# A change to a kernel

A Trainium2 kernel in Tile for eight cores. Each change is traced through the code before it is run; then its result is given, and at the end why.

## The inputs

From the reference program:

~~~python
D_MODEL = 1024
BATCH = 1
SEQ = 512
DEPTH = 1
CHUNK = 64
N_META = 16
LEAD = CHUNK - N_META
Q_BLOCK = 128
FOX_HEADS = 8
FOX_HEAD_DIM = 64
FOX_WIDTH = FOX_HEADS * FOX_HEAD_DIM
GDN_HEADS = 8
GDN_KEY_DIM = 128
GDN_VAL_DIM = 128
GDN_K_WIDTH = GDN_HEADS * GDN_KEY_DIM
GDN_V_WIDTH = GDN_HEADS * GDN_VAL_DIM
GDN_CONV_CH = 2 * GDN_K_WIDTH + GDN_V_WIDTH
CONV_WIDTH = 4
D_FF = ((8 * D_MODEL + 3 * 256 - 1) // (3 * 256)) * 256
IN_SPLIT_SIZES = (FOX_WIDTH, FOX_WIDTH, FOX_WIDTH, FOX_HEADS,
                  GDN_K_WIDTH, GDN_K_WIDTH, GDN_V_WIDTH,
                  GDN_HEADS, GDN_HEADS, GDN_V_WIDTH,
                  D_MODEL, D_MODEL)
IN_WIDTH = sum(IN_SPLIT_SIZES)
ALPHA = (2.0 * DEPTH) ** 0.25
BETA = (8.0 * DEPTH) ** -0.25
LN_EPS = 1e-5
NORM_EPS = 1e-6
kernel_name = 'hybrid_fox_gdn_deepnorm_block'
_drawn_inputs = setup_float32
def setup_float32(seed: int = 0) -> dict:
    key = jax.random.key(0)
    ks = jax.random.split(key, 20)
    def nrm(k, shape, scale):
        return jax.random.normal(k, shape, jnp.float32) * scale
    dt = jnp.exp(jax.random.uniform(ks[8], (DEPTH, GDN_HEADS), jnp.float32,
                                    minval=float(np.log(1e-3)), maxval=float(np.log(1e-1))))
    return {
        'x': nrm(ks[0], (BATCH, SEQ, D_MODEL), 1.0),
        'meta_tokens': nrm(ks[1], (N_META, D_MODEL), 1.0),
        'ln_in_g': 1.0 + nrm(ks[2], (D_MODEL,), 0.02),
        'ln_in_b': nrm(ks[3], (D_MODEL,), 0.02),
        'w_in': nrm(ks[4], (DEPTH, D_MODEL, IN_WIDTH), D_MODEL ** -0.5),
        'b_f': 3.0 + nrm(ks[5], (DEPTH, FOX_HEADS), 0.1),
        'conv_w': nrm(ks[6], (DEPTH, CONV_WIDTH, GDN_CONV_CH), CONV_WIDTH ** -0.5),
        'a_log': jnp.log(jax.random.uniform(ks[7], (DEPTH, GDN_HEADS), jnp.float32, minval=1.0, maxval=16.0)),
        'dt_bias': dt + jnp.log(-jnp.expm1(-dt)),
        'gdn_norm_w': 1.0 + nrm(ks[9], (DEPTH, GDN_VAL_DIM), 0.02),
        'w_out_a': nrm(ks[10], (DEPTH, FOX_WIDTH, D_MODEL), FOX_WIDTH ** -0.5),
        'w_out_b': nrm(ks[11], (DEPTH, GDN_V_WIDTH, D_MODEL), GDN_V_WIDTH ** -0.5),
        'w_o': nrm(ks[12], (DEPTH, D_MODEL, D_MODEL), D_MODEL ** -0.5 * BETA),
        'ln1_g': 1.0 + nrm(ks[13], (DEPTH, D_MODEL), 0.02),
        'ln1_b': nrm(ks[14], (DEPTH, D_MODEL), 0.02),
        'w_gate': nrm(ks[15], (DEPTH, D_MODEL, D_FF), D_MODEL ** -0.5),
        'w_up': nrm(ks[16], (DEPTH, D_MODEL, D_FF), D_MODEL ** -0.5),
        'w_down': nrm(ks[17], (DEPTH, D_FF, D_MODEL), D_FF ** -0.5 * BETA),
        'ln2_g': 1.0 + nrm(ks[18], (DEPTH, D_MODEL), 0.02),
        'ln2_b': nrm(ks[19], (DEPTH, D_MODEL), 0.02),
    }
def setup_float32(seed=0):
    import zlib
    import numpy as np
    out = dict(_drawn_inputs(seed))
    spreads = {}
    factors = {'b_f': 64.0,
     'gdn_norm_w': 24.609,
     'ln1_b': 2.744,
     'ln2_g': 24.606,
     'ln2_b': 24.093,
     'w_out_a': 5.759}
    for name, (base, spread) in spreads.items():
        noise = np.random.default_rng([zlib.crc32(name.encode()), seed]).standard_normal(out[name].shape)
        drawn = base * np.exp(spread * noise) if base else spread * noise
        out[name] = __import__('jax').numpy.asarray(drawn.astype(out[name].dtype))
    for name, factor in factors.items():
        out[name] = (out[name] * factor).astype(out[name].dtype)
    return out
def setup_inputs():
    return {k: jnp.asarray(v).astype(jnp.bfloat16) for k, v in setup_float32(0).items()}
~~~

## The kernel

This version passes the check below.

~~~python
import numpy as np
import ml_dtypes
import concourse.bass as bass
from concourse import mybir
BF = mybir.dt.bfloat16
F32 = mybir.dt.float32
AF = mybir.ActivationFunctionType
OP = mybir.AluOpType
AX = mybir.AxisListType
ALPHA = 2.0 ** 0.25
LN_EPS = 1e-5
NORM_EPS = 1e-6
LN2 = float(np.log(2.0))
D = 1024
DFF = 2816
COL = dict(qa=0, ka=512, va=1024, fa=1536, gb=1544, ab=4616, bb=4624, zb=4632, ga=5656, gbt=6680)
GROUPS = [(0, 3, 112, 384), (3, 5, 384, 640)]
FB = [(0, 128), (128, 128), (256, 96)]
C8 = ("core_a", "core_b", "hbm")
def input_shard_spec():
    return {"w_gate": (None, None, C8), "w_up": (None, None, C8), "w_down": (None, C8, None)}
def _consts():
    p = np.arange(128)
    ident = np.eye(128)
    lstrict = (p[:, None] > p[None, :]).astype(np.float64)
    j = p[:, None]
    i = p[None, :]
    m_d = ((i > j) & (i // 16 == j // 16)).astype(np.float64)
    m_o = ((i > j) & (i // 16 != j // 16)).astype(np.float64)
    neg = np.where(i > j, -1e30, 0.0)
    ones = np.ones((128, 128))
    uext = (p[:, None] <= np.arange(640)[None, :]).astype(np.float64)
    return np.concatenate([ident, lstrict, m_d, m_o, neg, ones, uext], axis=1)
def kernel(tc, ins, outs):
    nc = tc.nc
    out = outs[0]
    G8 = [list(range(8))]
    v, s, pe, gp, sy = nc.vector, nc.scalar, nc.tensor, nc.gpsimd, nc.sync
    w_in = ins["w_in"][0]
    cst_np = _consts()
    cst_d = nc.inline_tensor(cst_np.astype(ml_dtypes.bfloat16), name="cst_d")
    a2 = np.kron(np.ones((2, 2)), np.eye(64)) / 2
    a4 = np.kron(np.ones((4, 4)), np.eye(32)) / 4
    avg_np = np.concatenate([a2, a4], axis=1)
    avg_d = nc.inline_tensor(avg_np.astype(np.float32), name="avg_d")
    import contextlib
    es = contextlib.ExitStack()
    with es:
        cp = es.enter_context(tc.tile_pool(name="cp", bufs=1))
        sp = es.enter_context(tc.tile_pool(name="sp", bufs=1))
        pp = es.enter_context(tc.tile_pool(name="pp", bufs=2, space=bass.MemoryType.PSUM))
        pb = es.enter_context(tc.tile_pool(name="pb", bufs=1, space=bass.MemoryType.PSUM))
        def S(name, shape, dt=BF, bufs=None, tag=None):
            return sp.tile(shape, dt, name=name, tag=tag or name, **({} if bufs is None else dict(bufs=bufs)))
        def PS(shape, dt=F32, q="M"):
            return pp.tile(shape, dt, name="ps" + q, tag=q, bufs=1 if q in "MG" else 2)
        xt = [S(f"x{c}", [128, 1024]) for c in range(5)]
        cst = cp.tile([128, cst_np.shape[1]], BF, name="cst")
        hnT = S("hnT", [128, 8, 640])
        nhalf = cp.tile([128, 8], F32, name="nhalf")
        idpad = cp.tile([128, 512], BF, name="idpad")
        v.memset(idpad[:, 128:512], 0.0)
        v.memset(xt[0][96:112, :], 0.0)
        v.memset(nhalf[:], -0.5)
        epsc = cp.tile([128, 3], F32, name="epsc")
        v.memset(epsc[:], 0.0)
        v.memset(epsc[:, 1:2], LN_EPS / ALPHA ** 2)
        v.memset(hnT[:, :, 0:112], 0.0)
        def loadx(eng, c):
            eng.dma_start(out=xt[c][:], in_=ins["x"][0, 128 * (c - 1):128 * c, :])
        s.dma_start(out=xt[0][112:128, :], in_=ins["meta_tokens"][:, :])
        loadx(sy, 1)
        s.dma_start(out=cst[:, 0:128], in_=cst_d[:, 0:128])
        loadx(sy, 2)
        loadx(s, 3)
        loadx(sy, 4)
        dummy = S("dummy", [128, 1], F32)
        s.activation(out=dummy[:], in_=nhalf[:, 0:1], func=AF.Exp)
        cv = [S(f"cv{jj}", [128, 640]) for jj in range(3)]
        qT = S("qT", [128, 640])
        kT = S("kT", [128, 640])
        P2 = [S(f"P{n}", [128, 640]) for n in range(2)]
        rows = cp.tile([28, 128], BF, name="rows")
        gp.memset(qT[64:128, :], 0.0)
        gp.memset(kT[64:128, :], 0.0)
        for n, nm in enumerate(("ln_in_g", "ln_in_b")):
            gp.dma_start(out=rows[8 * n:8 * n + 8, :], in_=ins[nm][:].rearrange("(k p) -> k p", p=128))
        for t in cv + P2:
            gp.memset(t[:, 0:112], 0.0)
        ident = cst[:, 0:128]
        gp.tensor_copy(out=idpad[:, 0:128], in_=ident)
        lstrict = cst[:, 128:256]
        m_d = cst[:, 256:384]
        m_o = cst[:, 384:512]
        negm = cst[:, 512:640]
        ones = cst[:, 640:768]
        uext = cst[:, 768:1408]
        def warm(n, after=None, w=384):
            pw = pb.tile([128, 1024], F32, name="pw", tag="big")
            with tc.issue_after(after) if after is not None else contextlib.nullcontext():
                for _ in range(n):
                    r = pe.matmul(pw[:, 0:w], idpad[:, 128:256], idpad[:, 128:128 + w], start=True, stop=True)
            return r.ins
        pid_sy = sy.partition_id()
        for jj in range(3):
            sy.dma_start(out=rows[16 + 4 * jj:20 + 4 * jj, :],
                         in_=ins["conv_w"][0, :, 1024 * jj:1024 * jj + 1024][:, bass.ds(pid_sy * 128, 128)])
        wfab = cp.tile([128, 8, 3], BF, name="wfab")
        par = cp.tile([128, 3], BF, name="par")
        wqkv = cp.tile([128, 8, 384], BF, name="wqkv")
        def wslice(col, width, pid):
            return w_in[:, COL[col]:COL[col] + 8 * width][:, bass.ds(pid * width, width)].rearrange("(k p) c -> p k c", p=128)
        def load_qkv(jj):
            sy.dma_start(out=wqkv[:, :, 128 * jj:128 * jj + 128],
                         in_=w_in[:, 1544 + 1024 * jj:2568 + 1024 * jj][:, bass.ds(pid_sy * 128, 128)].rearrange("(k p) c -> p k c", p=128))
        load_qkv(1)
        for n, nm in enumerate(("fa", "ab", "bb")):
            sy.dma_start(out=wfab[:, :, n:n + 1],
                         in_=w_in[:, COL[nm]:COL[nm] + 8][:, bass.ds(pid_sy, 1)].rearrange("(k p) c -> p k c", p=128))
        for n, nm in enumerate(("b_f", "dt_bias", "a_log")):
            sy.dma_start(out=par[:, n:n + 1], in_=ins[nm][:, bass.ds(pid_sy, 1)].partition_broadcast(128).rearrange("p a b -> p (a b)"))
        load_qkv(2)
        load_qkv(0)
        sy.dma_start(out=cst[:, 128:768], in_=cst_d[:, 128:768])
        sy.dma_start(out=cst[:, 768:1408], in_=cst_d[:, 768:1408])
        wvz = cp.tile([128, 8, 192], BF, name="wvz")
        sy.dma_start(out=wvz[:, :, 64:192], in_=wslice("zb", 128, pid_sy))
        sy.dma_start(out=wvz[:, :, 0:64], in_=wslice("va", 64, pid_sy))
        wqk = cp.tile([128, 8, 128], BF, name="wqk")
        sy.dma_start(out=wqk[:, :, 0:64], in_=wslice("qa", 64, pid_sy))
        sy.dma_start(out=wqk[:, :, 64:128], in_=wslice("ka", 64, pid_sy))
        gnw = cp.tile([128, 128], BF, name="gnw")
        sy.dma_start(out=gnw[:], in_=ins["gdn_norm_w"][0:1, :].partition_broadcast(128).rearrange("p a b -> p (a b)"))
        def wchunk(nm, view, shape, tag=None, bufs=1):
            t = cp.tile([128] + list(shape), BF, name="w_" + nm, tag=tag or "w_" + nm, bufs=bufs)
            sy.dma_start(out=t[:], in_=view)
            return t
        def rowsw(ap, r0, n):
            return ap[r0:r0 + n * 128, :].rearrange("(k p) c -> p k c", p=128)
        def gate_chunk(n):
            return wchunk(f"g{n}", w_in[:, COL["ga"] + 512 * n:COL["ga"] + 512 * n + 512].rearrange("(k p) c -> p k c", p=128), (8, 512), tag="wgate", bufs=2)
        wgate = [gate_chunk(0), gate_chunk(1)]
        woa = wchunk("oa", rowsw(ins["w_out_a"][0], 0, 4), (4, 1024))
        wob = cp.tile([128, 8, 1024], BF, name="wob", tag="wob")
        for n in range(2):
            sy.dma_start(out=wob[:, 4 * n:4 * n + 4, :], in_=rowsw(ins["w_out_b"][0], 512 * n, 4))
        wo = [wchunk(f"o{n}", rowsw(ins["w_o"][0], 512 * n, 4), (4, 1024)) for n in range(2)]
        wgu = cp.tile([128, 8, 704], BF, name="wgu")
        sy.dma_start(out=wgu[:, :, 0:352], in_=ins["w_gate"][0].rearrange("(k p) c -> p k c", p=128))
        sy.dma_start(out=wgu[:, :, 352:704], in_=ins["w_up"][0].rearrange("(k p) c -> p k c", p=128))
        wd = cp.tile([128, 3, 1024], BF, name="wd")
        sy.dma_start(out=wd[:, 0:2, :], in_=ins["w_down"][0][0:256, :].rearrange("(k p) c -> p k c", p=128))
        sy.dma_start(out=wd[0:96, 2, :], in_=ins["w_down"][0][256:352, :])
        ln1g = cp.tile([128, 512], BF, name="ln1g")
        for h in range(2):
            sy.dma_start(out=ln1g[64 * h:64 * h + 64, :],
                         in_=ins["ln1_g"][0:1, 512 * h:512 * h + 512].partition_broadcast(64).rearrange("p a b -> p (a b)"))
        b1row = cp.tile([1, 1024], BF, name="b1row")
        sy.dma_start(out=b1row[:], in_=ins["ln1_b"][0:1, :])
        avg = cp.tile([128, 256], F32, name="avg")
        sy.dma_start(out=avg[:], in_=avg_d[:, :])
        ln2g = cp.tile([128, 256], BF, name="ln2g")
        ln2b = cp.tile([128, 256], BF, name="ln2b")
        for t, nm in ((ln2g, "ln2_g"), (ln2b, "ln2_b")):
            for h in range(4):
                sy.dma_start(out=t[32 * h:32 * h + 32, :],
                             in_=ins[nm][0:1, 256 * h:256 * h + 256].partition_broadcast(32).rearrange("p a b -> p (a b)"))
        wgate += [gate_chunk(2), gate_chunk(3)]
        mvs = [S(f"mv{c}", [128, 5], F32) for c in range(5)]
        def stats(c):
            r0 = 96 if c == 0 else 0
            m = mvs[c][r0:128, :]
            x = xt[c][r0:128, :]
            if c in (0, 4):
                junk = S("junk", [128, 1024], tag="sg0")
                s.activation(out=junk[r0:128, :], in_=x, func=AF.Copy, scale=-1.0 / 1024.0, accum_out=m[:, 4:5])
                s.activation(out=junk[r0:128, :], in_=x, func=AF.Square, bias=m[:, 4:5], accum_out=m[:, 1:2])
                return
            st = S(f"st{c}", [128, 2, 6], F32)
            for hh in range(2):
                v.bn_stats(out=st[r0:128, hh, :], in_=x[:, 512 * hh:512 * hh + 512])
            v.bn_aggr(out=m[:, 0:2], in_=st[r0:128].rearrange("p a b -> p (a b)"))
            v.tensor_scalar(out=m[:, 2:3], in0=m[:, 1:2], scalar1=LN_EPS, scalar2=None, op0=OP.add)
            return gp.tensor_tensor(out=m[:, 3:4], in0=m[:, 2:3], in1=nhalf[:, 0:1], op=OP.pow)
        def norm(c):
            r0 = 96 if c == 0 else 0
            m = mvs[c][r0:128, :]
            x = xt[c][r0:128, :]
            if c in (0, 4):
                v.tensor_scalar(out=x, in0=x, scalar1=m[:, 4:5], scalar2=m[:, 3:4], op0=OP.add, op1=OP.mult)
            else:
                v.tensor_scalar(out=x, in0=x, scalar1=m[:, 0:1], scalar2=m[:, 3:4], op0=OP.subtract, op1=OP.mult)
        def to_feature_major(gi, k):
            t0, t1, c0, c1 = GROUPS[gi]
            pst = PS([128, 384], BF, q="BMBG"[k % 4])
            for c in range(t0, t1):
                r0 = 96 if c == 0 else 0
                pe.transpose(pst[:, 128 * (c - t0) + r0:128 * (c - t0) + 128], xt[c][r0:128, 128 * k:128 * k + 128], ident[r0:128, r0:128])
            src = pst[:, c0 - 128 * t0:c1 - 128 * t0]
            if k in ((0, 2, 3, 5, 6), (1, 4, 7))[gi]:
                s.activation(out=hnT[:, k, c0:c1], in_=src, func=AF.Identity, scale=rc[:, k:k + 1], bias=rc[:, 8 + k:9 + k])
            else:
                v.tensor_scalar(out=hnT[:, k, c0:c1], in0=src, scalar1=rc[:, k:k + 1], scalar2=rc[:, 8 + k:9 + k], op0=OP.mult, op1=OP.add)
        ET = mybir.EngineType
        rc = cp.tile([128, 28], F32, name="rc")
        diag = [[cp.tile([128, 128], BF, name=f"dg{jj}{i}") for i in range(4)] for jj in range(3)]
        def dg(jj, i):
            return gp.tensor_scalar(out=diag[jj][i][:], in0=ident, scalar1=rc[:, 16 + 4 * jj + i:17 + 4 * jj + i], scalar2=None, op0=OP.mult)
        def stats_tail(c):
            r0 = 96 if c == 0 else 0
            m = mvs[c][r0:128, :]
            v.tensor_scalar(out=m[:, 2:3], in0=m[:, 1:2], scalar1=1.0 / 1024.0, scalar2=LN_EPS, op0=OP.mult, op1=OP.add)
            gp.tensor_tensor(out=m[:, 3:4], in0=m[:, 2:3], in1=nhalf[r0:128, 0:1], op=OP.pow)
        parf = cp.tile([128, 3], F32, name="parf")
        nea = cp.tile([128, 1], F32, name="nea")
        sc = S("sc", [128, 2, 5], F32)
        sa = S("sa", [128, 2, 5], F32)
        y0 = S("y0", [128, 2, 5], F32)
        ey = S("ey", [128, 2, 5], F32)
        dn = S("dn", [128, 2, 5], F32)
        hi = S("hi", [128, 2, 5])
        lo = S("lo", [128, 2, 5], F32)
        hif = S("hif", [128, 5], F32)
        lob = S("lob", [128, 2, 5])
        bet = S("bet", [128, 5], F32)
        hold = {}
        psf = [None, None]
        def fab(gi):
            t0, t1 = GROUPS[gi][0:2]
            psf[gi] = PS([128, 3, 3], q="AM"[gi])
            for c in range(t0, t1):
                for k in range(8):
                    pe.matmul(psf[gi][:, c - t0, :], hnT[:, k, 128 * c:128 * c + 128], wfab[:, k, :], start=(k == 0), stop=(k == 7))
        def softplus(gi):
            t0, t1 = GROUPS[gi][0:2]
            g = slice(t0, t1)
            p = psf[gi][:, 0:t1 - t0, :]
            sa_, sc_, y_, e_, d_ = [t[:, :, g] for t in (sa, sc, y0, ey, dn)]
            v.tensor_scalar(out=sc[:, 0, g], in0=p[:, :, 0], scalar1=parf[:, 0:1], scalar2=-1.0, op0=OP.add, op1=OP.mult)
            yield
            v.tensor_scalar(out=sc[:, 1, g], in0=p[:, :, 1], scalar1=parf[:, 1:2], scalar2=None, op0=OP.add)
            yield
            v.scalar_tensor_tensor(out=sa_, in0=sc_, scalar=-1.0, in1=sc_, op0=OP.mult, op1=OP.min)
            s.activation(out=sa_, in_=sa_, func=AF.Exp)
            s.activation(out=bet[:, g], in_=p[:, :, 2], func=AF.Tanh, scale=0.5)
            yield
            v.tensor_scalar(out=y_, in0=sa_, scalar1=LN2 - 1.0, scalar2=1.0, op0=OP.mult, op1=OP.add)
            yield
            v.tensor_scalar(out=bet[:, g], in0=bet[:, g], scalar1=0.5, scalar2=0.5, op0=OP.mult, op1=OP.add)
            v.tensor_tensor(out=y_, in0=y_, in1=sa_, op=OP.mult)
            s.activation(out=e_, in_=y_, func=AF.Exp)
            yield
            v.scalar_tensor_tensor(out=d_, in0=sa_, scalar=1.0, in1=e_, op0=OP.add, op1=OP.add)
            yield
            v.scalar_tensor_tensor(out=e_, in0=sa_, scalar=1.0, in1=e_, op0=OP.add, op1=OP.subtract)
            yield
            v.reciprocal(out=d_, in_=d_)
            yield
            v.tensor_tensor(out=e_, in0=e_, in1=d_, op=OP.mult)
            yield
            v.scalar_tensor_tensor(out=sa_, in0=e_, scalar=2.0, in1=y_, op0=OP.mult, op1=OP.add)
            yield
            v.scalar_tensor_tensor(out=sc_, in0=sc_, scalar=0.0, in1=sa_, op0=OP.max, op1=OP.add)
            yield
            v.tensor_scalar(out=sc[:, 1, g], in0=sc[:, 1, g], scalar1=nea[:], scalar2=None, op0=OP.mult)
            yield
            v.tensor_copy(out=hi[:, :, g], in_=sc_)
            yield
            v.tensor_copy(out=hif[:, g], in_=hi[:, 1, g])
            v.tensor_tensor(out=lo[:, :, g], in0=sc_, in1=hi[:, :, g], op=OP.subtract)
            yield
        vz = S("vz", [128, 5, 192])
        vf = vz[:, :, 0:64]
        zw = S("zw", [128, 5, 128])
        decT = S("decT", [128, 5, 128])
        Ebc = S("Ebc", [128, 5, 128])
        egc = S("egc", [128, 5], F32)
        dm = [S(f"dm{n}", [128, 5, 128]) for n in range(3)]
        bigs = [S(f"big{n}", [128, 4096]) for n in range(4)]
        def part(n, i, w):
            return bigs[n][:, 5 * w * i:5 * w * (i + 1)].rearrange("p (c w) -> p c w", w=w)
        Nd, No, Ld, Lo, X0, N2 = [part(0, i, 128) for i in range(6)]
        L2, N4, L4, L8, X1, X2 = [part(1, i, 128) for i in range(6)]
        X3, Qn, QT, Q2, Q2T, Q4 = [part(2, i, 128) for i in range(6)]
        V0, V1, V2 = [part(3, i, 256) for i in range(3)]
        V3, UW = [S(nm, [128, 5, 256]) for nm in ("V3", "UW")]
        kdec = S("kdec", [128, 5, 128])
        MT = S("MT", [128, 5, 128])
        attnT = S("attnT", [128, 5, 128])
        qdT = S("qdT", [128, 5, 128])
        Qe = S("Qe", [128, 5, 128])
        ssk = S("ssk", [128, 5], F32)
        ssq = S("ssq", [128, 5], F32)
        rk = S("rk", [128, 5], F32)
        irk = S("irk", [128, 5], F32)
        bcol = S("bcol", [128, 5], F32)
        brk = S("brk", [128, 5], F32)
        kdc = S("kdc", [128, 5], F32)
        St = S("St", [128, 5, 128])
        Ya = S("Ya", [128, 4, 64])
        Yb = S("Yb", [128, 4, 128])
        def bc3(m, nt):
            return m.unsqueeze(1).broadcast_to([128, nt, 128])
        def evac(o, i, eng, scale=None):
            if eng == "a":
                s.activation(out=o, in_=i, func=AF.Copy, scale=1.0 if scale is None else scale)
            elif scale is None:
                v.tensor_copy(out=o, in_=i)
            else:
                v.tensor_scalar(out=o, in0=i, scalar1=scale, scalar2=None, op0=OP.mult)
        def delta(gi):
            t0, t1, c0, c1 = GROUPS[gi]
            nt = t1 - t0
            n = c1 - c0
            T = range(t0, t1)
            gl = slice(t0, t1)
            sl = slice(128 * t0, c1)
            c1st = max(t0, 1)
            TT = range(c1st, t1)
            q = "AB"[gi]
            ew = v if gi == 0 else gp
            def conv(jj):
                cb = hold["cb"]
                ps = PS([128, 512], q=q)
                for k in range(8):
                    pe.matmul(ps[:, 0:n], wqkv[:, k, 128 * jj:128 * jj + 128], hnT[:, k, c0:c1], start=(k == 0), stop=(k == 7))
                evac(cb[jj][:, c0:c1], ps[:, 0:n], "a")
                ps2 = PS([128, 512], q=q)
                for sh in range(4):
                    pe.matmul(ps2[:, 0:n], diag[jj][3 - sh][:], cb[jj][:, c0 - sh:c1 - sh], start=(sh == 0), stop=(sh == 3))
                th = S("th" + q, [128, 272], F32, bufs=1)
                s.activation(out=th[:, 0:n], in_=ps2[:, 0:n], func=AF.Tanh, scale=0.5)
                v.scalar_tensor_tensor(out=cv[jj][:, c0:c1], in0=th[:, 0:n], scalar=1.0, in1=ps2[:, 0:n], op0=OP.add, op1=OP.mult)
            def norm2(n_, jj):
                sq = hold["sq"]
                if gi == 0 or jj == 1:
                    s.activation(out=sq[n_][:, sl], in_=cv[jj][:, sl], func=AF.Square)
                else:
                    gp.tensor_tensor(out=sq[n_][:, sl], in0=cv[jj][:, sl], in1=cv[jj][:, sl], op=OP.mult)
                pss = PS([128, 8], q=q)
                for c in T:
                    pe.matmul(pss[:, c - t0:c - t0 + 1], sq[n_][:, 128 * c:128 * c + 128], ones[:, 0:1], start=True, stop=True)
                return pss
            def mm_all(dst, lt, r, eng, tiles=T, scale=None):
                ps = PS([128, len(tiles), 128], q=q)
                for m_, c in enumerate(tiles):
                    pe.matmul(ps[:, m_, :], lt[:, c, :], r[:, c, :], start=True, stop=True)
                evac(dst[:, tiles[0]:tiles[-1] + 1, :], ps[:], eng, scale)
            def mm_add(dst, lt, src):
                ps = PS([128, nt, 128], q=q)
                for c in T:
                    pe.matmul(ps[:, c - t0, :], lt[:, c, :], src[:, c, :], start=True, stop=True)
                v.tensor_tensor(out=dst[:, gl, :], in0=ps[:], in1=src[:, gl, :], op=OP.add)
            def mm_vec(dst, src, lt, tiles, eng="a"):
                tiles = list(tiles)
                for a in range(0, len(tiles), 2):
                    two = tiles[a:a + 2]
                    w = slice(two[0], two[-1] + 1)
                    ps = PS([128, len(two), 256], q=q)
                    for m_, c in enumerate(two):
                        if dst is UW:
                            pe.matmul(ps[:, m_, :], ident, src[:, c, :], start=True, stop=False)
                        pe.matmul(ps[:, m_, :], lt[:, c, :], src[:, c, :], start=(dst is not UW), stop=True)
                    if dst is UW:
                        for m_, c in enumerate(two):
                            evac(UW[:, c, :], ps[:, m_, :], eng, brk[:, c:c + 1])
                    elif dst is V1:
                        evac(dst[:, w, :], ps[:], eng)
                    else:
                        v.tensor_tensor(out=dst[:, w, :], in0=ps[:], in1=src[:, w, :], op=OP.add)
            ps = PS([128, 512], q=q)
            for k in range(8):
                pe.matmul(ps[:, 0:n], wqkv[:, k, 128:256], hnT[:, k, c0:c1], start=(k == 0), stop=(k == 7))
                if k < 7:
                    yield
            if gi == 1:
                yield
            if gi == 0:
                yield
            cb = hold["cb"]
            evac(cb[1][:, c0:c1], ps[:, 0:n], "a")
            ps2 = PS([128, 512], q=q)
            for sh in range(4):
                hold["conv"] = pe.matmul(ps2[:, 0:n], diag[1][3 - sh][:], cb[1][:, c0 - sh:c1 - sh], start=(sh == 0), stop=(sh == 3))
            if gi == 0:
                yield
            th = S("th" + q, [128, 272], F32, bufs=1)
            s.activation(out=th[:, 0:n], in_=ps2[:, 0:n], func=AF.Tanh, scale=0.5)
            yield
            hold["stt"] = v.scalar_tensor_tensor(out=cv[1][:, c0:c1], in0=th[:, 0:n], scalar=1.0, in1=ps2[:, 0:n], op0=OP.add, op1=OP.mult)
            yield
            pss = norm2(0, 1)
            yield
            v.tensor_scalar(out=ssk[:, gl], in0=pss[:, 0:nt], scalar1=4 * NORM_EPS, scalar2=None, op0=OP.add)
            yield
            v.reciprocal(out=bcol[:, gl], in_=ssk[:, gl])
            yield
            v.tensor_tensor(out=bcol[:, gl], in0=bcol[:, gl], in1=bet[:, gl], op=OP.mult)
            gp.tensor_tensor(out=rk[:, gl], in0=ssk[:, gl], in1=nhalf[:, gl], op=OP.pow)
            yield
            gm = [[S(f"gm{a}{c}", [128, 128]) for a in range(2)] for c in T]
            psd = PS([128, nt, 128], q=q)
            for c in T:
                g2 = gm[c - t0]
                v.tensor_scalar(out=g2[0][:], in0=uext[:, 0:128], scalar1=hif[:, c:c + 1], scalar2=None, op0=OP.mult)
                v.tensor_scalar(out=g2[1][:], in0=uext[:, 0:128], scalar1=lo[:, 1, c:c + 1], scalar2=None, op0=OP.mult)
                for a in range(2):
                    pe.matmul(psd[:, c - t0, :], lstrict, g2[a][:], start=(a == 0), stop=(a == 1))
                yield
            s.activation(out=decT[:, gl, :], in_=psd[:], func=AF.Exp)
            psk = PS([128, nt, 128], q=q)
            for c in T:
                kc = cv[1][:, 128 * c:128 * c + 128]
                pe.matmul(psk[:, c - t0, :], kc, kc, start=True, stop=True)
            yield
            for c in T:
                v.scalar_tensor_tensor(out=dm[0][:, c, :], in0=psk[:, c - t0, :], scalar=bcol[:, c:c + 1], in1=decT[:, c, :], op0=OP.mult, op1=OP.mult)
            v.tensor_tensor(out=Nd[:, gl, :], in0=dm[0][:, gl, :], in1=bc3(m_d, nt), op=OP.mult)
            gp.tensor_tensor(out=No[:, c1st:t1, :], in0=dm[0][:, c1st:t1, :], in1=bc3(m_o, t1 - c1st), op=OP.mult)
            yield
            psl = PS([128, nt, 256], BF, q=q)
            for c in T:
                pe.transpose(psl[:, c - t0, 0:128], Nd[:, c, :], ident)
            evac(Ld[:, gl, :], psl[:, :, 0:128], "a")
            v.tensor_tensor(out=X0[:, gl, :], in0=bc3(ident, nt), in1=Nd[:, gl, :], op=OP.subtract)
            yield
            mm_all(N2, Ld, Nd, "a")
            mm_all(L2, Nd, Ld, "d")
            yield
            conv(2)
            yield
            mm_all(L4, N2, L2, "a")
            mm_add(X1, L2, X0)
            mm_all(N4, L2, N2, "a")
            yield
            psl = PS([128, nt, 128], BF, q=q)
            for c in TT:
                pe.transpose(psl[:, c - t0, :], No[:, c, :], ident)
            evac(Lo[:, c1st:t1, :], psl[:, c1st - t0:nt, :], "d")
            mm_add(X2, L4, X1)
            mm_all(L8, N4, L4, "a")
            yield
            psg = PS([128, 8], q=q)
            for c in T:
                for a in range(2):
                    pe.matmul(psg[:, c - t0:c - t0 + 1], gm[c - t0][a][:], ones[:, 0:1], start=(a == 0), stop=(a == 1))
            s.activation(out=egc[:, gl], in_=psg[:, 0:nt], func=AF.Exp)
            pst = PS([128, nt, 256], BF, q=q)
            for c in T:
                pe.transpose(pst[:, c - t0, 0:128], cv[2][:, 128 * c:128 * c + 128], ident)
                pe.transpose(pst[:, c - t0, 128:256], cv[1][:, 128 * c:128 * c + 128], ident)
            mm_add(X3, L8, X2)
            for c in T:
                s.activation(out=V0[:, c, 0:128], in_=pst[:, c - t0, 0:128], func=AF.Copy, scale=irk[:, c:c + 1])
                s.activation(out=V0[:, c, 128:256], in_=pst[:, c - t0, 128:256], func=AF.Copy, scale=egc[:, c:c + 1])
                v.tensor_scalar(out=kdec[:, c, :], in0=pst[:, c - t0, 128:256], scalar1=kdc[:, c:c + 1], scalar2=None, op0=OP.mult)
            yield
            mm_all(Qn, Lo, X3, "a", TT, -1.0)
            mm_all(QT, X3, Lo, "d", TT, -1.0)
            mm_vec(V1, V0, X3, T)
            if t0 == 0:
                gp.tensor_scalar(out=UW[:, 0, :], in0=V1[:, 0, :], scalar1=brk[:, 0:1], scalar2=None, op0=OP.mult)
            yield
            mm_all(Q2, QT, Qn, "a", TT)
            mm_vec(V2, V1, Qn, TT)
            mm_all(Q2T, Qn, QT, "a", TT)
            yield
            mm_vec(V3, V2, Q2, TT)
            mm_all(Q4, Q2T, Q2, "a", TT)
            yield
            conv(0)
            yield
            mm_vec(UW, V3, Q4, TT)
            yield
            gp.tensor_tensor(out=dm[2][:, gl, :], in0=decT[:, gl, :], in1=bc3(uext[:, 0:128], nt), op=OP.mult)
            psq = PS([128, nt, 128], q=q)
            for c in TT:
                pe.matmul(psq[:, c - t0, :], cv[1][:, 128 * c:128 * c + 128], cv[0][:, 128 * c:128 * c + 128], start=True, stop=True)
            for c in TT:
                v.scalar_tensor_tensor(out=attnT[:, c, :], in0=psq[:, c - t0, :], scalar=rk[:, c:c + 1], in1=dm[2][:, c, :], op0=OP.mult, op1=OP.mult)
            pse = PS([128, nt, 128], q=q)
            for c in T:
                for a in range(2):
                    pe.matmul(pse[:, c - t0, :], ones, gm[c - t0][a][:], start=(a == 0), stop=(a == 1))
            s.activation(out=Ebc[:, gl, :], in_=pse[:], func=AF.Exp)
            gp.tensor_tensor(out=qdT[:, c1st:t1, :], in0=cv[0][:, 128 * c1st:c1].rearrange("p (c t) -> p c t", t=128), in1=Ebc[:, c1st:t1, :], op=OP.mult)
            pss = norm2(1, 0)
            v.tensor_scalar(out=ssq[:, gl], in0=pss[:, 0:nt], scalar1=128.0 * NORM_EPS, scalar2=512.0 * NORM_EPS * NORM_EPS, op0=OP.mult, op1=OP.add)
        with tc.manual_schedule(engines={ET.DVE, ET.Activation, ET.Pool, ET.PE}):
            warm(20)
            psr = PS([128, 28], BF)
            pe.transpose(psr[:, 0:28], rows[:], ident[0:28, 0:28])
            warm(5)
            stats(0)
            stats(1)
            stats(2)
            stats(4)
            v.tensor_copy(out=rc[:], in_=psr[:, 0:28])
            norm(1)
            stats_tail(0)
            norm(2)
            norm(0)
            dg(1, 0)
            stats(3)
            stats_tail(4)
            for i in range(1, 4):
                last_p = dg(1, i)
            dA, dB = delta(0), delta(1)
            warm(8)
            def adv(g, n=1):
                for _ in range(n):
                    next(g)
            for k in range(8):
                to_feature_major(0, k)
                if k < 2:
                    warm(1, w=256)
                if k == 1:
                    norm(3)
                    norm(4)
                if k > 1:
                    next(dA)
            v.tensor_copy(out=parf[:], in_=par[:])
            cA, cB = softplus(0), softplus(1)
            for k in range(8):
                to_feature_major(1, k)
                if k < 2:
                    next(dA)
                if k == 4:
                    fab(0)
                    s.activation(out=nea[:], in_=parf[:, 2:3], func=AF.Exp)
                    v.tensor_scalar(out=nea[:], in0=nea[:], scalar1=-1.0, scalar2=None, op0=OP.mult)
                if k > 4:
                    adv(cA)
            cb = [S(f"cb{jj}", [128, 640], tag=f"x{jj}") for jj in range(3)]
            hold["cb"] = cb
            hold["sq"] = [S(f"sq{jj}", [128, 640], tag=f"x{3 + jj}") for jj in range(2)]
            for t in cb:
                v.memset(t[:, 96:112], 0.0)
            adv(dA)
            adv(cA, 2)
            fab(1)
            adv(dB, 8)
            adv(cB, 3)
            adv(dA)
            for _ in range(3):
                adv(cA)
                adv(cB)
            adv(dB)
            for _ in range(6):
                adv(cA)
                adv(cB)
            adv(dA, 2)
            adv(dB, 2)
            for _ in range(2):
                adv(cB)
                adv(dA)
            hold["pe"] = hold["conv"].ins
            hold["v"] = hold["stt"].ins
            adv(dA, 5)
            adv(dB, 3)
            adv(dA)
            adv(dB, 3)
            adv(dA)
            adv(dB, 2)
            for gl in (slice(0, 3), slice(3, 5)):
                v.scalar_tensor_tensor(out=irk[:, gl], in0=ssk[:, gl], scalar=0.5, in1=rk[:, gl], op0=OP.mult, op1=OP.mult)
                v.tensor_tensor(out=kdc[:, gl], in0=rk[:, gl], in1=decT[:, gl, 127], op=OP.mult)
                last_v = v.tensor_tensor(out=brk[:, gl], in0=bet[:, gl], in1=rk[:, gl], op=OP.mult)
        with tc.issue_after(last_p.ins):
            for jj in (2, 0):
                for i in range(4):
                    dg(jj, i)
            gp.memset(qT[64:69, :], 1.0)
            gp.memset(qT[96:101, :], 1.0)
        gw = cp.tile([128, 128], F32, name="gw")
        gp.tensor_scalar(out=gw[:], in0=gnw[:], scalar1=0.5, scalar2=None, op0=OP.mult)
        streams = [dA, dB]
        while streams:
            streams = [g for g in streams if next(g, streams) is not streams]
        for c in range(5):
            w = 64 if c == 0 else 192
            ps = PS([128, 192], q="G")
            with tc.issue_after(hold["pe"]):
                for k in range(8):
                    pe.matmul(ps[:, 0:w], hnT[:, k, 128 * c:128 * c + 128], wvz[:, k, 0:w], start=(k == 0), stop=(k == 7))
            s.copy(out=vz[:, c, 0:w], in_=ps[:, 0:w])
            if c > 0:
                thz = S("thz", [128, 128], F32)
                s.activation(out=thz[:], in_=vz[:, c, 64:192], func=AF.Tanh, scale=0.5)
                zz = S("zz", [128, 128], F32)
                with tc.issue_after(last_v.ins):
                    v.scalar_tensor_tensor(out=zz[:], in0=thz[:], scalar=1.0, in1=vz[:, c, 64:192], op0=OP.add, op1=OP.mult)
                gp.tensor_tensor(out=zw[:, c, :], in0=zz[:], in1=gw[:], op=OP.mult)
        Ef = S("Ef", [128, 5], F32)
        v.tensor_copy(out=Ef[:], in_=Ebc[:, :, 127])
        for c in range(1, 5):
            psa = PS([128, 2, 128], q="AABB"[c - 1])
            pe.matmul(psa[:, 0, :], UW[:, c, 128:256], attnT[:, c, :], start=True, stop=True)
            v.tensor_tensor(out=Qe[:, c, :], in0=qdT[:, c, :], in1=psa[:, 0, :], op=OP.subtract)
            if c < 4:
                pe.matmul(psa[:, 1, :], UW[:, c, 128:256], kdec[:, c, :], start=True, stop=True)
                v.scalar_tensor_tensor(out=MT[:, c, :], in0=ident, scalar=Ef[:, c:c + 1], in1=psa[:, 1, :], op0=OP.mult, op1=OP.subtract)
        osc = S("osc", [128, 5], F32)
        oms = S("oms", [128, 5], F32)
        for c in range(0, 5):
            if c > 0:
                pso = PS([128, 128], q="AAABB"[c])
                pe.matmul(pso[:], Qe[:, c, :], St[:, c, :], start=True, stop=False)
                pe.matmul(pso[:], attnT[:, c, :], UW[:, c, 0:128], start=False, stop=True)
                osq = S("osq", [128, 128], BF, bufs=2)
                s.activation(out=osq[:], in_=pso[:], func=AF.Square, accum_out=oms[:, c:c + 1])
                v.scalar_tensor_tensor(out=osc[:, c:c + 1], in0=oms[:, c:c + 1], scalar=1.0 / 128.0, in1=ssq[:, c:c + 1], op0=OP.mult, op1=OP.add)
                gp.tensor_tensor(out=osc[:, c:c + 1], in0=osc[:, c:c + 1], in1=nhalf[:, 0:1], op=OP.pow)
                v.scalar_tensor_tensor(out=Yb[:, c - 1, :], in0=pso[:], scalar=osc[:, c:c + 1], in1=zw[:, c, :], op0=OP.mult, op1=OP.mult)
            if c < 4:
                pss2 = PS([128, 128], q="AAABB"[c])
                if c > 0:
                    pe.matmul(pss2[:], MT[:, c, :], St[:, c, :], start=True, stop=False)
                pe.matmul(pss2[:], kdec[:, c, :], UW[:, c, 0:128], start=(c == 0), stop=True)
                v.tensor_copy(out=St[:, c + 1, :], in_=pss2[:])
        for gi, (t0, t1, c0, c1) in enumerate(GROUPS):
            n = c1 - c0
            ps = PS([128, 512])
            with tc.issue_after(hold["pe"]):
                for k in range(8):
                    pe.matmul(ps[:, 0:n], wqk[:, k, :], hnT[:, k, c0:c1], start=(k == 0), stop=(k == 7))
            s.activation(out=qT[0:64, c0:c1], in_=ps[0:64, 0:n], func=AF.Copy, scale=0.125)
            v.tensor_copy(out=kT[0:64, c0:c1], in_=ps[64:128, 0:n])
        pre = S("pre", [128, 2, 5], F32)
        gp.tensor_copy(out=lob[:], in_=lo[:])
        gp.memset(pre[:, 0, 0:1], 0.0)
        for c in range(1, 5):
            gp.tensor_tensor(out=pre[:, 0, c:c + 1], in0=pre[:, 0, c - 1:c], in1=sc[:, 0, c - 1:c], op=OP.add)
        preb = S("preb", [128, 2, 5])
        gp.tensor_copy(out=preb[:, 0, :], in_=pre[:, 0, :])
        gp.tensor_tensor(out=pre[:, 1, :], in0=pre[:, 0, :], in1=preb[:, 0, :], op=OP.subtract)
        gp.tensor_copy(out=preb[:, 1, :], in_=pre[:, 1, :])
        psc = PS([5, 128])
        for n, (l_, r_) in enumerate(((hi[:, 0, :], uext[:, 0:128]), (lob[:, 0, :], uext[:, 0:128]), (preb[:, 0, :], ones), (preb[:, 1, :], ones))):
            pe.matmul(psc[:], l_, r_, start=(n == 0), stop=(n == 3))
        cu = S("cu", [5, 2, 128])
        v.tensor_copy(out=cu[:, 0, :], in_=psc[:])
        v.tensor_tensor(out=cu[:, 1, :], in0=psc[:], in1=cu[:, 0, :], op=OP.subtract)
        for n, r0 in enumerate((64, 96)):
            gp.tensor_tensor(out=kT[r0:r0 + 5, :].rearrange("p (c t) -> p c t", t=128), in0=cu[:, n, :].unsqueeze(1).broadcast_to([5, 5, 128]),
                            in1=ident[0:5, 0:5].unsqueeze(2).broadcast_to([5, 5, 128]), op=OP.mult)
        for c in range(1, 5):
            ps = pb.tile([128, 1024], F32, name="big", tag="big")
            base = 240
            q = qT[:, 128 * c:128 * c + 128]
            end = 128 * (c + 1)
            e1 = min(end, 384)
            pe.matmul(ps[:, base:base + e1 - 112], q, kT[:, 112:e1], start=True, stop=(c > 2), skip_group_check=True)
            if end > 384:
                pe.matmul(ps[:, 512:512 + end - 384], q, kT[:, 384:end], start=True, stop=False, skip_group_check=True)
            dcol = base + 128 * c - 112
            pe.matmul(ps[:, dcol:dcol + 128], ident, negm, start=False, stop=True, skip_group_check=True)
            nkeys = end - 112
            nmx = S(f"nmx{c}", [128, 1], F32)
            v.reduce_max(out=nmx[:], in_=ps[:, base:base + nkeys], axis=AX.X, negate=True)
            P = P2[c % 2]
            sm = S(f"sm{c}", [128, 2], F32)
            s.activation(out=P[:, 112:end], in_=ps[:, base:base + nkeys], func=AF.Exp, bias=nmx[:], accum_out=sm[:, 0:1])
            v.reciprocal(out=sm[:, 1:2], in_=sm[:, 0:1])
            pt = PS([128, 5, 128], BF)
            for kc in range(c + 1):
                pe.transpose(pt[:, kc, :], P[:, 128 * kc:128 * kc + 128], ident)
            PT = S("PT", [128, 5, 128], BF, bufs=2)
            evac(PT[:, 0:c + 1, :], pt[:, 0:c + 1, :], "a")
            py = PS([128, 64])
            for kc in range(c + 1):
                pe.matmul(py[:], PT[:, kc, :], vf[:, kc, :], start=(kc == 0), stop=(kc == c))
            v.tensor_scalar(out=Ya[:, c - 1, :], in0=py[:], scalar1=sm[:, 1:2], scalar2=None, op0=OP.mult)
        pid_v = v.partition_id()
        hoT = S("hoT", [128, 8, 64])
        with tc.issue_after(hold["v"]):
            v.tensor_copy(out=hoT[:].rearrange("p k (t q) -> p k t q", q=16),
                      in_=hnT[:, :, 128:640].rearrange("p k (t q) -> p k t q", q=128)[:, :, :, bass.ds(pid_v * 16, 16)])
        sg = [S(f"sg{n}", [128, 8, 64], F32) for n in range(2)]
        def gate(n):
            ps = PS([128, 4, 64], q="G")
            for m in range(4):
                for k in range(8):
                    pe.matmul(ps[:, m, :], wgate[n][:, k, 128 * m:128 * m + 128], hoT[:, k, :], start=(k == 0), stop=(k == 7))
            dst = sg[n // 2][:, 4 * (n % 2):4 * (n % 2) + 4, :]
            s.activation(out=dst, in_=ps[:], func=AF.Tanh, scale=0.5)
            gp.tensor_scalar(out=dst, in0=dst, scalar1=1.0, scalar2=0.5 / ALPHA, op0=OP.add, op1=OP.mult)
        for n in range(4):
            gate(n)
        R1a = S("R1a", [64, 8, 64])
        R1b = S("R1b", [64, 8, 128])
        pat = "R (S p) t f -> S (t p) R f"
        with tc.collective(replica_groups=G8, shared_outs=[R1a[:], R1b[:]], sems=2) as cc:
            ia = cc.remote_dma_broadcast_einops(R1a[:], Ya[:], remote_sem=cc.sems[0], rearrange=pat)
            ib = cc.remote_dma_broadcast_einops(R1b[:], Yb[:], remote_sem=cc.sems[1], rearrange=pat)
            cc.wait_inc(cc.sems[0], ia, acquire=[R1a[:]])
            cc.wait_inc(cc.sems[1], ib, acquire=[R1b[:]])
        yT = S("yT", [128, 12, 64], tag="x2")
        pst = PS([128, 4, 64], BF, q="A")
        for n in range(4):
            pe.transpose(pst[:, n, :], R1a[:, 2 * n:2 * n + 2, :].rearrange("p a b -> p (a b)"), ident[0:64, 0:64])
        v.tensor_copy(out=yT[:, 0:4, :], in_=pst[:])
        pst = PS([128, 8, 64], BF, q="B")
        for n in range(8):
            pe.transpose(pst[:, n, :], R1b[:, n, :], ident[0:64, 0:64])
        s.copy(out=yT[:, 4:8, :], in_=pst[:, 0:4, :])
        v.tensor_copy(out=yT[:, 8:12, :], in_=pst[:, 4:8, :])
        mixT = S("mixT", [128, 8, 64], tag="x1")
        tA = S("tA", [128, 8, 64], F32, tag="x0")
        psA = PS([128, 8, 64], q="A")
        for m in range(8):
            for k in range(4):
                pe.matmul(psA[:, m, :], woa[:, k, 128 * m:128 * m + 128], yT[:, k, :], start=(k == 0), stop=(k == 3))
        v.tensor_tensor(out=tA[:], in0=sg[0][:], in1=psA[:], op=OP.mult)
        for hh in range(4):
            psB = PS([128, 2, 64], q="BM"[hh % 2])
            for m in range(2):
                for k in range(8):
                    pe.matmul(psB[:, m, :], wob[:, k, 128 * (2 * hh + m):128 * (2 * hh + m) + 128], yT[:, 4 + k, :], start=(k == 0), stop=(k == 7))
            sl = slice(2 * hh, 2 * hh + 2)
            tB = S("tB", [128, 2, 64], F32, bufs=2)
            v.tensor_tensor(out=tB[:], in0=sg[1][:, sl, :], in1=psB[:], op=OP.mult)
            v.tensor_tensor(out=mixT[:, sl, :], in0=tB[:], in1=tA[:, sl, :], op=OP.add)
        def ln_parts(ps, tagn, a, xm, mid):
            st = S("lst" + tagn, [128, 9], F32)
            v.bn_stats(out=st[:, 0:6], in_=ps[:])
            v.bn_aggr(out=st[:, 6:8], in_=st[:, 0:6])
            v.scalar_tensor_tensor(out=st[:, 7:8], in0=st[:, 6:7], scalar=st[:, 6:7], in1=st[:, 7:8], op0=OP.mult, op1=OP.add)
            v.tensor_scalar(out=st[:, 8:9], in0=st[:, 6:7], scalar1=-1.0, scalar2=None, op0=OP.mult)
            pq = PS([128, 3], q="G")
            pair = pe.matmul(pq[:], avg[:, a:a + 128], st[:, 6:9], start=True, stop=True).ins
            mm = S("lmm" + tagn, [128, 5], F32)
            v.tensor_tensor(out=mm[:, 0:3], in0=pq[:], in1=epsc[:], op=OP.add)
            v.scalar_tensor_tensor(out=mm[:, 3:4], in0=mm[:, 0:1], scalar=mm[:, 2:3], in1=mm[:, 1:2], op0=OP.mult, op1=OP.add)
            gp.tensor_tensor(out=mm[:, 4:5], in0=mm[:, 3:4], in1=nhalf[:, 0:1], op=OP.pow)
            mid(xm, mm[:, 2:3])
            return mm[:, 4:5], pair
        psz = PS([128, 512], q="A")
        for jj in range(4):
            for hh in range(2):
                o = psz[64 * hh:64 * hh + 64, 0:512] if jj == 0 else psz[64 * hh:64 * hh + 64, 128 * jj:128 * jj + 128]
                pe.matmul(o, hoT[:, 4 * hh + jj, :], idpad[:] if jj == 0 else ident, start=(jj == 0), stop=False,
                          tile_position=(0, 64 * hh), skip_group_check=True)
        for k in range(8):
            for hh in range(2):
                last_o = pe.matmul(psz[64 * hh:64 * hh + 64, :], mixT[:, k, :], wo[k // 4][:, k % 4, 512 * hh:512 * hh + 512], start=False, stop=(k == 7),
                          tile_position=(0, 64 * hh), skip_group_check=True)
        xn = S("xn", [128, 512], tag="x3")
        xm = S("xm", [128, 512], tag="x4")
        hP = [S(f"hP{n}", [128, 4, 64]) for n in range(2)]
        pT = [PS([128, 256], q="BM"[n]) for n in range(2)]
        for n in range(2):
            pe.matmul(pT[n][:], idpad[0:1, 128:256], idpad[0:1, 128:384], start=True, stop=False, skip_group_check=True)
            for jj in range(4):
                k = 4 * n + jj
                pe.matmul(pT[n][:, 64 * jj:64 * jj + 64], b1row[0:1, 128 * k:128 * k + 128], ones[0:1, 0:64], start=False, stop=False, skip_group_check=True)
        warm(4, last_o.ins)
        def centre(o, nm):
            v.scalar_tensor_tensor(out=o[:], in0=psz[:], scalar=nm, in1=ln1g[:], op0=OP.add, op1=OP.mult)
        rstd, pair = ln_parts(psz, "1", 0, xm, centre)
        warm(7, pair)
        v.tensor_scalar(out=xn[:], in0=xm[:], scalar1=rstd, scalar2=None, op0=OP.mult)
        for n in range(2):
            for jj in range(4):
                last_t = pe.matmul(pT[n][:, 64 * jj:64 * jj + 64], xn[64 * n:64 * n + 64, 128 * jj:128 * jj + 128], ident[64 * n:64 * n + 64, 64 * n:64 * n + 64],
                          start=False, stop=(jj == 3), skip_group_check=True)
        v.tensor_copy(out=hP[0][:].rearrange("p k t -> p (k t)"), in_=pT[0][:])
        s.copy(out=hP[1][:].rearrange("p k t -> p (k t)"), in_=pT[1][:])
        warm(12, last_t.ins)
        def h1blk(k):
            return hP[k // 4][:, k % 4, :]
        hall = S("hall", [128, 2, 8, 256], tag="big0")
        part_ = S("partial", [128, 4, 1024], tag="big1")
        R2 = S("R2", [128, 2, 8, 256], tag="big2")
        ev = cp.tile([128, 8, 1024], BF, name="ev", tag="wob")
        actT = S("actT", [128, 3, 2, 256], tag="hnT")
        with tc.collective(replica_groups=G8, shared_outs=[hall[:], R2[:], ev[:]], sems=6) as cc:
            for n in range(2):
                inc = cc.remote_dma_broadcast_einops(hall[:, n], hP[n][:].rearrange("p k t -> p (k t)"), remote_sem=cc.sems[n], repeat="R p f -> S p R f")
                cc.wait_inc(cc.sems[n], inc, acquire=[hall[:, n]])
            for hf in range(2):
                psu = [[PS([128, 256], q=("AA", "BB", "MG")[m][g]) for g in range(2)] for m in range(3)]
                for n in range(2):
                    for m, (o, w) in enumerate(FB):
                        for g in range(2):
                            for kk, k in enumerate(range(4 * n, 4 * n + 4)):
                                mv_ = hall[:, n].rearrange("p r (k t i) -> p t r k i", k=4, t=4)[:, 2 * hf:2 * hf + 2, :, kk, :]
                                pe.matmul(psu[m][g][0:w, :], wgu[:, k, 352 * g + o:352 * g + o + w], mv_, start=(n == 0 and kk == 0), stop=(n == 1 and kk == 3))
                for m, (o, w) in enumerate(FB):
                    tf = S("tf", [128, 256], F32, bufs=2)
                    s.activation(out=tf[0:w, :], in_=psu[m][0][0:w, :], func=AF.Tanh, scale=0.5)
                    sf = S("sf", [128, 256], F32, bufs=2)
                    v.scalar_tensor_tensor(out=sf[0:w, :], in0=tf[0:w, :], scalar=1.0, in1=psu[m][0][0:w, :], op0=OP.add, op1=OP.mult)
                    v.scalar_tensor_tensor(out=actT[0:w, m, hf, :], in0=sf[0:w, :], scalar=0.5 / ALPHA, in1=psu[m][1][0:w, :], op0=OP.mult, op1=OP.mult)
            def down(hf, nh):
                for t2 in range(2):
                    psd = PS([128, 512], q="AB"[t2])
                    for m, (o, w) in enumerate(FB):
                        pe.matmul(psd[:], actT[0:w, m, hf, 128 * t2:128 * t2 + 128], wd[0:w, m, 512 * nh:512 * nh + 512], start=(m == 0), stop=(m == 2))
                    o_ = part_[:, 2 * hf + t2, 512 * nh:512 * nh + 512]
                    if t2 == 0:
                        s.copy(out=o_, in_=psd[:])
                    else:
                        v.tensor_copy(out=o_, in_=psd[:])
                return sum(cc.remote_dma_broadcast_einops(
                    R2[32 * fq:32 * fq + 32, hf], part_[:, 2 * hf:2 * hf + 2, 256 * fq:256 * fq + 256],
                    remote_sem=cc.sems[2 + hf], rearrange="R (S p) t f -> S (t p) R f") for fq in (2 * nh, 2 * nh + 1))
            def finish(hf):
                psy = PS([128, 256], q="AB"[hf])
                for j in range(2):
                    for fq in range(4):
                        o_ = psy[32 * fq:32 * fq + 32, 128 * j:256] if j == 0 else psy[32 * fq:32 * fq + 32, 128:256]
                        pe.matmul(o_, h1blk(2 * fq + j)[:, 32 * hf:32 * hf + 32], idpad[:, 0:256] if j == 0 else ident, start=(j == 0), stop=False,
                                  tile_position=(0, 32 * fq), skip_group_check=True)
                for r in range(8):
                    pe.matmul(psy[:], ident, R2[:, hf, r, :], start=False, stop=(r == 7), skip_group_check=True)
                xf = S(f"xf{hf}", [128, 256], F32, tag=f"sg{hf}")
                def centre_g(o, nm, psy=psy):
                    v.scalar_tensor_tensor(out=o[:], in0=psy[:], scalar=nm, in1=ln2g[:], op0=OP.add, op1=OP.mult)
                rstd, _ = ln_parts(psy, f"2{hf}", 128, xf, centre_g)
                fin = S(f"fin{hf}", [128, 256])
                v.scalar_tensor_tensor(out=fin[:], in0=xf[:], scalar=rstd, in1=ln2b[:], op0=OP.mult, op1=OP.add)
                return fin
            def gather(hf, fin):
                tot = sum(cc.remote_dma_broadcast_einops(
                    ev[32 * hf:32 * hf + 32, :, 256 * fq:256 * fq + 256], fin[32 * fq:32 * fq + 32, :],
                    remote_sem=cc.sems[4 + hf], repeat="R p f -> S p R f") for fq in range(4))
                cc.wait_inc(cc.sems[4 + hf], tot, acquire=[ev[32 * hf:32 * hf + 32]])
                for t2 in range(2):
                    eng = (sy, s)[t2]
                    q0 = 32 * hf + 16 * t2
                    r0 = 256 * hf + 128 * t2
                    eng.dma_start(out=out[0, r0:r0 + 128, :].rearrange("(r i) f -> i r f", r=8), in_=ev[q0:q0 + 16, :, :])
            tot = down(0, 0) + down(0, 1)
            cc.wait_inc(cc.sems[2], tot, acquire=[R2[:, 0]])
            tot = down(1, 0) + down(1, 1)
            cc.wait_inc(cc.sems[3], tot, acquire=[R2[:, 1]])
            fin0 = finish(0)
            fin1 = finish(1)
            gather(0, fin0)
            gather(1, fin1)
~~~

## The check

Each version is built for the chip and then run in the instruction-level simulator with its race detector on. The run must end, and the outputs must be finite and agree with the reference within bounds. A version can fail by a data race, a semaphore race, a deadlock, NaN or inf, wrong values, a read of memory that it has not written, or a refusal by the build. The simulator fills memory that was never written with NaN and refuses most reads of bytes that still belong to an earlier tile. Tile gives a tile its slot at its first write; tiles of one tag take their slots in the order in which the code first writes them, while other ready work may be reordered; a deadlock over slots is found when the kernel is built.

## Change 1, to the kernel above

~~~diff
--- before.py
+++ after.py
@@ -506,14 +506,12 @@
             for i in range(1, 4):
                 last_p = dg(1, i)
             dA, dB = delta(0), delta(1)
-            warm(8)
+            warm(5)
             def adv(g, n=1):
                 for _ in range(n):
                     next(g)
             for k in range(8):
                 to_feature_major(0, k)
-                if k < 2:
-                    warm(1, w=256)
                 if k == 1:
                     norm(3)
                     norm(4)
@@ -538,28 +536,28 @@
                 v.memset(t[:, 96:112], 0.0)
             adv(dA)
             adv(cA, 2)
+            adv(dA, 2)
             fab(1)
             adv(dB, 8)
-            adv(cB, 3)
+            adv(dA)
+            for _ in range(3):
+                adv(cB)
+                adv(cA)
             adv(dA)
             for _ in range(3):
                 adv(cA)
                 adv(cB)
             adv(dB)
-            for _ in range(6):
+            for _ in range(3):
                 adv(cA)
                 adv(cB)
-            adv(dA, 2)
-            adv(dB, 2)
-            for _ in range(2):
-                adv(cB)
-                adv(dA)
             hold["pe"] = hold["conv"].ins
             hold["v"] = hold["stt"].ins
             adv(dA, 5)
-            adv(dB, 3)
+            adv(cB, 2)
+            adv(dB, 2)
             adv(dA)
-            adv(dB, 3)
+            adv(dB, 6)
             adv(dA)
             adv(dB, 2)
             for gl in (slice(0, 3), slice(3, 5)):
~~~

### Trace

1. The diff, hunk by hunk.
   - `warm(8)` becomes `warm(5)`: filler matmuls into PSUM tag `big`.
   - `warm(1, w=256)` for `k < 2` is removed: same tag.
   - `adv(dA, 2)` is added before `fab(1)`: moves group 0's conv tail (`thA`, `cv[1]`).
   - `adv(cB, 3)` becomes `adv(dA)` plus a three-trip loop of `cB`, `cA`: softplus order on `sc`, `sa`, `y0`, `ey`, `dn`, `bet`.
   - The six-trip `cA`/`cB` loop becomes three trips.
   - `adv(dA, 2)`, `adv(dB, 2)` and the two-trip `cB`/`dA` loop are removed.
   - After `hold["v"]`, `adv(dB, 3)` becomes `adv(cB, 2)` and `adv(dB, 2)`; the later `adv(dB, 3)` becomes `adv(dB, 6)`.

2. The fillers. `warm` writes `pw` through `pe.matmul(pw[:, 0:w], idpad[:, 128:256], ...)`, and no line reads `pw`. Only `r.ins` is returned, and the altered calls discard it. Losing these matmuls removes no producer and no semaphore that another line names. This closes as a matter of speed only.

3. The steps of `delta`, counted by yields.
   - Seven yields follow k = 0..6, and the eighth follows k = 7.
   - For dA, call 9 does the evacuation into `cb[1]` and the conv, 10 the tanh, 11 the `cv[1]` product, 12 `norm2`, 13 `ssk`, 14 the reciprocal, 15 `bcol` and `rk`, 16 to 18 the three `gm` tiles, 19 `decT` and `psk`, 20 `Nd` and `No`.
   - dB has no yield between conv and tanh. Its call 9 is conv plus tanh, 10 the product, 11 `norm2`, 12 `ssk`, 13 the reciprocal, 14 `bcol` and `rk`, 15 and 16 the `gm` tiles, 17 `decT`, 18 `Nd`, 19 `Ld` and `X0`.

4. dA in the new order. The two feature-major loops give 6 + 2 = 8 calls. Then come 1 (9), 2 (11), 1 (12), 1 (13), then 5 (18), 1 (19) and 1 (20). The old total was 21. The remaining steps run in `streams`, so dA loses nothing. Is `hold["stt"]` set before `hold["v"]` reads it? Call 11 of dA sets it, and that call comes earlier. `hold["conv"]` is set by call 9. Both keys exist; `hold["v"]` now names group 0's product rather than group 1's, which changes only a placement edge for `hoT`.

5. PSUM tag `A` with its two slots. dA's `ps` and `psf[0]` from `fab(0)` occupy them, and `ps2` takes a free slot after the evacuation. `pss` of call 12 needs a free slot too. The last reader of `psf[0]` is the tanh into `bet` in softplus call 3. By `adv(cA, 2)` cA stands at 3 + 2 = 5, so that reader is issued earlier. No cycle forms here.

6. dB in the new order: 8, then 1 (9), then 2 (11), 6 (17), 2 (19). The old total was also 19. The later lines for `irk`, `kdc` and `brk` need `ssk`, `rk` and `decT` of columns 3 and 4, all reached by call 17.

7. The steps of `softplus`.
   - 1: `sc` row 0. 2: `sc` row 1. 3: `sa` and the tanh. 4: `y_`. 5: `bet`. 6: `d_`. 7: `e_`. 8: reciprocal. 9: `e_`. 10: `sa_`. 11: `sc_`.
   - 12: `v.tensor_scalar(out=sc[:, 1, g], in0=sc[:, 1, g], scalar1=nea[:], ...)`.
   - 13: `v.tensor_copy(out=hi[:, :, g], in_=sc_)`.
   - 14: `hif[:, g]` and `lo[:, :, g]`.
   Fourteen calls are therefore needed for every write.

8. cA. The second feature-major loop gives 3 (k = 5, 6, 7), `adv(cA, 2)` makes 5, the new loop 8, the kept loop 11, the shortened loop 14. The old count was 3 + 2 + 3 + 6 = 14. Group 0 completes before `adv(dA, 5)`, whose calls 16 to 18 read `hif` and `lo` of columns 0 to 2.

9. cB. Old: 3 + 3 + 6 + 2 = 14. New: the added loop gives 3, the kept loop 6, the shortened loop 9, and `adv(cB, 2)` 11. Is cB advanced anywhere later? After the manual schedule the code has `streams = [dA, dB]`, which holds only the two delta generators; `cA` and `cB` do not appear again. So softplus of group 1 stops at the yield after call 11. Calls 12, 13 and 14 never run for columns 3 and 4.

10. Who else writes those bytes? `hi`, `lo` and `hif` are tiles with their own tags, written only in `softplus`. With `g = slice(3, 5)` missing, `hif[:, 3:5]`, `hi[:, :, 3:5]` and `lo[:, :, 3:5]` have no writer. `sc[:, 1, 3:5]` also stays without its `nea` factor.

11. The first read of them. `adv(dB, 6)` takes dB from 11 to 17. Call 14 reads `bet[:, 3:5]`, finished by softplus call 5, so it is sound. Call 15, c = 3, executes `v.tensor_scalar(out=g2[0][:], in0=uext[:, 0:128], scalar1=hif[:, c:c + 1], ...)` and then the same with `lo[:, 1, c:c + 1]`. Both operands are bytes nobody wrote. Call 16 repeats this for c = 4. Tags `hif` and `lo` are not shared, so no other tile supplies values there; the fill is NaN.

12. Propagation. The `gm` tiles of columns 3 and 4 enter `psd`, then `decT` through Exp, then the delta rule of those chunks. `gp.tensor_copy(out=lob[:], in_=lo[:])` and the matmul on `hi[:, 0, :]` spread the same hole into the attention bias. The path is straight-line code on every schedule.

13. Forecast. The one certain fault is group 1's softplus stopping three calls short, so `hif` and `lo` of columns 3 and 4 are read unwritten in dB's calls 15 and 16. Any NaN in the outputs would follow from that read, so the unwritten read ranks first. The other moved calls close.

Verdict before the run: it reads memory that it has not written, or goes out of bounds (chance of passing: 2 in 100).

### Result

The version read memory that it had not written, or went out of bounds.

~~~text
concourse.bass_interp.WorkerFailure: Worker process crashed during simulation: 1 (exit code 1), 2 (exit code 1), 3 (exit code 1), 4 (exit code 1), 5 (exit code 1), 6 (exit code 1), 7 (exit code 1), 8 (exit code 1)
Worker 1 raised RuntimeError: Attempt to read data for sbuf tensor lo_241 (id: 72) accessed memory that's partially uninitialized
(The other workers' errors are in this exception's `raised`, and on stderr.)
~~~

## Trying a fix

Step 9 found this fault. The message's `lo_241` is the tile `lo`, whose columns 3 and 4 stay unwritten on all eight workers. Naming `lo` rather than `hif` makes step 12's whole-tile copy into `lob` the likely first reader, ahead of step 11's.

~~~diff
--- before.py
+++ after.py
@@ -555,5 +555,5 @@
             hold["v"] = hold["stt"].ins
             adv(dA, 5)
-            adv(cB, 2)
+            adv(cB, 5)
             adv(dB, 2)
             adv(dA)
~~~

cB now makes 3 + 3 + 3 + 5 = 14 calls, matching the 14 yields of `softplus`, so no StopIteration arises. Columns 3 and 4 of `hif`, `hi` and `lo` are written before dB's call 15, and `sc` gets its `nea` factor. The patch adds no tile. The remaining risk is a second fault hidden by the first among the moved steps; the slot orders of tags `A` and `B` recount as sound. Chance of passing: 93 in 100.

The patched version read memory that it had not written, or went out of bounds.

~~~text
concourse.bass_interp.WorkerFailure: Worker process crashed during simulation: 1 (exit code 1), 2 (exit code 1), 3 (exit code 1), 4 (exit code 1), 5 (exit code 1), 6 (exit code 1), 7 (exit code 1), 8 (exit code 1)
Worker 1 raised RuntimeError: Attempt to read data for sbuf tensor cb2_465 (id: 111) accessed memory that's potentially conflicting with
- x2_108 (line 54, id: 8)
(The other workers' errors are in this exception's `raised`, and on stderr.)
~~~

### A second try, on top of the first

The run no longer names `lo`; the first fault is gone, and another that it hid shows. `cb2_465` is `cb[2]`, on tag `x2`, whose earlier tile is `x2_108`. Group 1's `conv(2)` reads columns 381 to 639 with `sh` up to 3, but writes only 384 to 639; 381 to 383 come from group 0's `conv(2)`. That is call 23 of dA and 21 of dB. The change left dA at 20 instead of 21, with dB at 19, so `streams` runs dA 21, dB 20, dA 22, dB 21: the read precedes its producer. Steps 4 and 6 missed this. One dA call is owed before `streams`. Making `adv(dA, 5)` six restores 19, 20, 21. The `conv(0)` calls, 30 and 28, share the slip and this cure.

~~~diff
--- before.py
+++ after.py
@@ -554,5 +554,5 @@
             hold["pe"] = hold["conv"].ins
             hold["v"] = hold["stt"].ins
-            adv(dA, 5)
+            adv(dA, 6)
             adv(cB, 5)
             adv(dB, 2)
~~~

With dA at 21 and dB at 19, `streams` issues dA 23 before dB 21 and dA 30 before dB 28, so both carries across column 384 have their writer first. dA's call 19 now comes earlier but needs only the `gm` tiles and `psd` of calls 16 to 18. Its tag `A` slot was last read in call 13. A third hidden fault is the remaining risk, and it looks small. Chance of passing: 94 in 100.

The patched version passed the check.

The run passes with cB at 14 calls and dA at 21, so both faults are cured in the simulator; the patched version was not run on a chip. The patch restores the totals of cB and dA, and so gives back the dropped calls of each. Extending `adv(cB, 2)` to five alone did not pass; the dA edit alone was not run. The second forecast's "needs only the `gm` tiles and `psd`" is false: the `psk` matmul of call 19 also reads `cv[1]`, written in call 11.

## Why change 1 failed

Two rules decide the case. First, by the check's terms, a version can fail by a read of SBUF bytes that no instruction wrote, and here the read of `lo` is refused. Before the change cB received 3 + 3 + 6 + 2 = 14 calls, so no later loop had to drain it. The change left it 11, and nothing later drains it.

Second, Tile derives a dependency from program order: a read that the code issues before its producer gets no wait for it from Tile, and under a reused tag the bytes still belong to the earlier tile; most reads of such bytes the check refuses. dA and dB are coupled through columns 381 to 383 of `cb[jj]`. Group 0's `conv(2)` stands two calls later in dA than group 1's stands in dB. `streams` takes dA first in each round, so dA must enter it at least two calls ahead. Before the change it entered at 21 against 19.

On a chip both would harm the result, by the code (not run): the decay of chunks 3 and 4 would be built from leftover bytes, and group 1's `conv(2)` and `conv(0)` would take three columns of stale data.

The trace in hindsight. The forecast of the first failure was right. Steps 7 and 9 decided it. Step 11's "The first read of them" places the refused read at dB's call 15, on `hif`; the message likely points to the copy into `lob`, which step 12 lists only as propagation. The cause is unaffected.

The trace missed a second fault that the first one hid. Step 4 recounted dA correctly, 21 to 20, but concluded "dA loses nothing" because `streams` runs the rest. Step 6 counted dB at 19, and neither step compared the two. Step 13's "The one certain fault" and "The other moved calls close" fail for the same reason. The total of dA's steps was kept, but its lead over dB was not.

The patched version keeps dA's earlier conv tail and the fewer fillers, and it passes. The doubts about those moves close for the simulator.

To carry over. When calls that advance generators are redistributed, total the `next` calls per generator against its yields, and check whether a later loop drains it; one that falls short and that nothing drains leaves its last steps undone. Where a later loop does drain two generators in turn, also compare their lead: if one reads what the other writes, the writer's step must still be issued first.
